# A change to a kernel

A Trainium2 kernel in Tile. Each change is traced through the code before it is run; then its result is given, and at the end why.

## The inputs

From the reference program:

~~~python
D_MODEL = 1024
BATCH = 1
SEQ = 1024
DEPTH = 1
N_META = 16
HEAD_DIM = 64
ATTN_HEADS = (D_MODEL // 2) // HEAD_DIM
KV_HEADS = 2
GQA_GROUP = ATTN_HEADS // KV_HEADS
ATTN_WIDTH = ATTN_HEADS * HEAD_DIM
KV_WIDTH = KV_HEADS * HEAD_DIM
LRU_WIDTH = D_MODEL // 2
LRU_BLOCKS = 8
LRU_BLOCK = LRU_WIDTH // LRU_BLOCKS
LRU_C = 8.0
CONV_WIDTH = 4
WINDOW = 128
BLOCK = 128
PAD = BLOCK - N_META
MIX_WIDTH = ATTN_WIDTH + LRU_WIDTH
IN_WIDTH = ATTN_WIDTH + 2 * KV_WIDTH + 2 * LRU_WIDTH
D_FF = 4 * D_MODEL
EPS = 1e-6
NEG = -1e30
kernel_name = "hymba_griffin_swa_sink_hybrid"
_drawn_inputs = setup_inputs
def setup_inputs(seed: int = 0) -> dict:
    key = jax.random.key(seed)
    ks = jax.random.split(key, 20)
    f32 = jnp.float32
    def nrm(k, shape, scale):
        return jax.random.normal(k, shape, f32) * scale
    u = jax.random.uniform(ks[10], (DEPTH, LRU_WIDTH), f32, 0.9, 0.999)
    a0 = u ** (1.0 / LRU_C)
    lru_lambda = jnp.log(a0) - jnp.log1p(-a0)
    return {
        "x": nrm(ks[0], (BATCH, SEQ, D_MODEL), 1.0),
        "meta_tokens": nrm(ks[1], (N_META, D_MODEL), 1.0),
        "g_pre_mix": 1.0 + nrm(ks[2], (DEPTH, D_MODEL), 0.05),
        "w_in": nrm(ks[3], (DEPTH, D_MODEL, IN_WIDTH), D_MODEL ** -0.5),
        "conv_w": nrm(ks[4], (DEPTH, CONV_WIDTH, LRU_WIDTH), CONV_WIDTH ** -0.5),
        "conv_b": nrm(ks[5], (DEPTH, LRU_WIDTH), 0.01),
        "w_a": nrm(ks[6], (DEPTH, LRU_BLOCKS, LRU_BLOCK, LRU_BLOCK), LRU_BLOCK ** -0.5),
        "b_a": nrm(ks[7], (DEPTH, LRU_WIDTH), 0.01),
        "w_x": nrm(ks[8], (DEPTH, LRU_BLOCKS, LRU_BLOCK, LRU_BLOCK), LRU_BLOCK ** -0.5),
        "b_x": nrm(ks[9], (DEPTH, LRU_WIDTH), 0.01),
        "lru_lambda": lru_lambda,
        "attn_sinks": nrm(ks[11], (DEPTH, ATTN_HEADS), 0.5),
        "w_out": nrm(ks[12], (DEPTH, MIX_WIDTH, D_MODEL), MIX_WIDTH ** -0.5),
        "g_post_mix": 1.0 + nrm(ks[13], (DEPTH, D_MODEL), 0.05),
        "g_pre_ffn": 1.0 + nrm(ks[14], (DEPTH, D_MODEL), 0.05),
        "w_ff1": nrm(ks[15], (DEPTH, D_MODEL, D_FF), D_MODEL ** -0.5),
        "w_ff2": nrm(ks[16], (DEPTH, D_FF, D_MODEL), D_FF ** -0.5),
        "g_post_ffn": 1.0 + nrm(ks[17], (DEPTH, D_MODEL), 0.05),
    }
def setup_inputs(seed=0):
    import zlib
    import numpy as np
    out = dict(_drawn_inputs(seed))
    spreads = {}
    factors = {'b_a': 33.567, 'b_x': 25.66, 'attn_sinks': 8.0}
    for name, (base, spread) in spreads.items():
        noise = np.random.default_rng([zlib.crc32(name.encode()), seed]).standard_normal(out[name].shape)
        drawn = base * np.exp(spread * noise) if base else spread * noise
        out[name] = __import__('jax').numpy.asarray(drawn.astype(out[name].dtype))
    for name, factor in factors.items():
        out[name] = (out[name] * factor).astype(out[name].dtype)
    return out
~~~

## The kernel

This version passes the check below. Parts that the changes do not touch are left out, as marked.

~~~python
import math
from contextlib import ExitStack, contextmanager
import concourse.bass as bass
import concourse.tile as tile
from concourse import mybir
from concourse.masks import make_identity
from concourse._compat import with_exitstack
F32 = mybir.dt.float32
F32R = mybir.dt.float32r
AF = mybir.ActivationFunctionType
ALU = mybir.AluOpType
PSUM = bass.MemoryType.PSUM
DRAM = bass.MemoryType.DRAM
P = 128
D = 1024
KC = D // P
T = 1024
NMETA = 16
TT = T + NMETA
HD = 64
NPAIR = 4
NLRU = 4
DFF = 4096
NFF = DFF // P
EPS = 1e-6
NEG = -1e30
FILL_LAG = 1000
Q_COL, K_COL, V_COL, X_COL, Y_COL = 0, 512, 640, 768, 1280
# ... lines 29 to 35 left out
):
# ... lines 37 to 39 left out
    const = ctx.enter_context(tc.tile_pool(name="const", bufs=1))
    small = ctx.enter_context(tc.tile_pool(name="small", bufs=4))
    slab = ctx.enter_context(tc.tile_pool(name="slab", bufs=1))
    ps = ctx.enter_context(tc.tile_pool(name="ps", bufs=2, space=PSUM))
    dpool = ctx.enter_context(tc.tile_pool(name="dpool", bufs=1, space=DRAM))
    bufs = {"raw": 2, "ws": 4, "a": 16, "b": 17, "c": 8, "d": 4, "e": 2}
    uid = [0]
    def slot(tag, shape, dt=F32):
        uid[0] += 1
        return slab.tile(shape, dt, tag=tag, name=f"{tag}{uid[0]}", bufs=bufs[tag])
    def pair(tag, shape):
        return slot(tag, shape, F32R), slot(tag, shape, F32R)
    def bank(tag, shape=(P, 512)):
        uid[0] += 1
        return ps.tile(list(shape), F32, tag=tag, name=f"ps_{tag}{uid[0]}")
    def f32(ap):
        return ap.bitcast(F32)
    @contextmanager
    def deferred(n):
        tc.cur_priority += n
        yield
        tc.cur_priority -= n
    last_lut = [None]
    def lut(*args, **kwargs):
        ins = nc.scalar.activation(*args, **kwargs).ins
        if last_lut[0] is not None:
            tc.add_manual_dep(
                ins, last_lut[0],
                mybir.DependencyInfo(
                    mybir.DependencyClass.NoSync, mybir.DependencyReason.DATA
                ),
                reason="lut",
            )
        last_lut[0] = ins.name
        return ins
    def split(hi, lo, src, eng=None):
        if eng is None:
            nc.scalar.copy(hi, src)
        else:
            eng.tensor_copy(hi, src)
        low = nc.vector.tensor_tensor(lo, src, f32(hi), op=ALU.subtract).ins
        mark[0] = low.name
        return low
    mark = [None]
    def behind(name, *inss):
        for ins in inss:
            tc.add_manual_dep(
                ins, name,
                mybir.DependencyInfo(
                    mybir.DependencyClass.NoSync, mybir.DependencyReason.DATA
                ),
                reason="order",
            )
    def split_scaled(hi, lo, src, scale):
        high = nc.scalar.activation(hi, src, AF.Copy, scale=scale).ins
        low = nc.vector.scalar_tensor_tensor(
            lo, src, scale, f32(hi), op0=ALU.mult, op1=ALU.subtract
        ).ins
        return high, low
    def mm3(dst, lhs, rhs, start, stop):
        (lh, ll), (rh, rl) = lhs, rhs
        nc.tensor.matmul(dst, lh, rh, start=start, stop=False, skip_group_check=True)
        nc.tensor.matmul(dst, lh, rl, start=False, stop=False, skip_group_check=True)
        last_mm[0] = nc.tensor.matmul(
            dst, ll, rh, start=False, stop=stop, skip_group_check=True
        ).ins.name
    last_mm = [None]
    ident = const.tile([P, P], F32, name="ident")
    make_identity(nc, ident)
    meta_t = slot("d", [NMETA, D])
    nc.sync.dma_start(meta_t, meta_tokens)
    xt = []
    def load_x(i):
        t_ = slot("c", [P, D])
        nc.sync.dma_start(t_, x[i * P : (i + 1) * P, :])
        xt.append(t_)
    load_x(0)
    load_x(1)
    g_r = const.tile([16, P], F32, name="g_r")
    nc.sync.dma_start(g_r[0:8, :], g_pre_mix.rearrange("o (k p) -> (o k) p", p=P))
    nc.sync.dma_start(g_r[8:16, :], g_pre_ffn.rearrange("o (k p) -> (o k) p", p=P))
    gcol = const.tile([P, 16], F32, name="gcol")
    pg = bank("o")
    nc.tensor.transpose(pg[:, :16], g_r, ident[:16, :16])
    nc.vector.tensor_copy(gcol, pg[:, :16])
    g_mix_col, g_ffn_col = gcol[:, 0:8], gcol[:, 8:16]
    half_pow = const.tile([P, 1], F32, name="half_pow")
    nc.gpsimd.memset(half_pow, -0.5)
    def rstd_of(ssq_parts, n=P):
        ms = small.tile([P, 1], F32, name="ms", tag="ms")
        if len(ssq_parts) == 1:
            nc.gpsimd.tensor_scalar(ms[:n], ssq_parts[0], EPS, None, op0=ALU.add)
        else:
            nc.vector.scalar_tensor_tensor(
                ms[:n], ssq_parts[0], EPS, ssq_parts[1], op0=ALU.add, op1=ALU.add
            )
        rs = small.tile([P, 1], F32, name="rs", tag="rs")
        last_pow[0] = nc.gpsimd.tensor_tensor(
            rs[:n], ms[:n], half_pow[:n], op=ALU.pow
        ).ins.name
        return rs[:n]
    last_pow = [None]
    eps_col = const.tile([P, 1], F32, name="eps_col")
    def load_root(ins):
        nc.gpsimd.memset(eps_col, EPS)
        root = small.tile([P, 1], F32, name="root", tag="root")
        behind(ins.name, lut(root, eps_col, AF.Sqrt))
    def root_rstd(ssq, bias, n=P):
        sd = small.tile([P, 1], F32, name="sd", tag="sd")
        lut(sd[:n], ssq, AF.Sqrt, bias=bias)
        rs = small.tile([P, 1], F32, name="rs", tag="rs")
        nc.vector.reciprocal(rs[:n], sd[:n])
        return rs[:n]
    def load_cols(cols, tag="ws"):
        raw = slot("raw", [P, KC, P])
        o = 0
        for c0, n in cols:
            w, lo = c0
            nc.sync.dma_start(
                raw[:, :, o : o + n],
                w[:, lo : lo + n].rearrange("(k p) c -> p k c", p=P),
            )
            o += n
        hi, lo_ = pair(tag, [P, KC, P])
        split(hi, lo_, raw)
        return hi, lo_
    def w_q(j):
        return load_cols(
            [((w_in, Q_COL + HD * j), HD), ((w_in, Q_COL + HD * (j + 4)), HD)]
        )
    def w_x_chunk(c):
        return load_cols([((w_in, X_COL + P * c), P)])
    def w_y_chunk(c):
        return load_cols([((w_in, Y_COL + P * c), P)])
    u = [pair("a", [P, TT]) for _ in range(KC)]
    RMS_SC = 1.0 / math.sqrt(D)
    def norm_rows(src, n, link=False):
        xn = slot("d", [P, D])
        ssq = small.tile([P, 1], F32, name="ssq", tag="ssq")
        ins = nc.scalar.activation(
            xn[:n], src, AF.Square, scale=RMS_SC, accum_out=ssq[:n]
        ).ins
        if link:
            chained(0, ins)
        rs = rstd_of([ssq[:n]], n)
        ins = nc.vector.tensor_scalar(xn[:n], src, rs, None, op0=ALU.mult).ins
        if link:
            chained(1, ins)
        return xn
    def project(w, pieces, sink):
        wh, wl = w
        for t0, n in pieces:
            acc = bank("acc")
            for kc in range(KC):
                uh, ul = u[kc]
                mm3(
                    acc[:, :n], (wh[:, kc, :], wl[:, kc, :]),
                    (uh[:, t0 : t0 + n], ul[:, t0 : t0 + n]),
                    kc == 0, kc == KC - 1,
                )
            sink(acc[:, :n], t0, n)
    def part(acc, w, piece, k, last=2):
        t0, n = piece
        for kc in range(KC):
            last_mm[0] = nc.tensor.matmul(
                acc[:, :n], w[k // 2][:, kc, :], u[kc][k % 2][:, t0 : t0 + n],
                start=k == 0 and kc == 0, stop=k == last and kc == KC - 1,
                skip_group_check=True,
            ).ins.name
    ALL = [(0, 272), (272, 256), (528, 256), (784, 256)]
    REAL2 = [(16, 512), (528, 512)]
    khh = [slot("b", [P, T], F32R) for _ in range(2)]
    kl = [slot("b", [P, T], F32R) for _ in range(2)]
    HALF = (slice(0, HD), slice(HD, P))
    for h in range(2):
        nc.gpsimd.memset(f32(kl[h][HALF[1 - h]]), 0.0)
    zeros = slot("ws", [P, 512], F32R)
    nc.vector.memset(f32(zeros), 0.0)
    vm = const.tile([P, 2, P], F32R, name="vm")
    flip = [0]
    idle = bank("acc")
    def load(n, cols, after=None):
        for _ in range(n):
            ins = nc.tensor.matmul(
                idle[:, :cols], zeros[:, :P], zeros[:, :cols], start=True, stop=True,
                skip_group_check=True,
            ).ins
            if after:
                behind(after, ins)
        return ins.name
    load(7, 512)
    load(6, 256)
    def normed(b):
        rows = [(meta_t, NMETA)] if b == 0 else []
        rows += [(xt[2 * b], P), (xt[2 * b + 1], P)]
        return [(norm_rows(s[:m], m), m) for s, m in rows]
    last = [None, None]
    def chained(e, ins):
        if last[e] is not None:
            behind(last[e], ins)
        last[e] = ins.name
    def high_w(raw, tag="ws"):
        hi, lo = pair(tag, [P, KC, P])
        chained(0, nc.scalar.copy(hi, raw).ins)
        return hi, lo
    def low_w(w, raw):
        chained(1, nc.vector.tensor_tensor(w[1], raw, f32(w[0]), op=ALU.subtract).ins)
    def transposed(b, xn, after=None):
        t0, n = ALL[b]
        for kc in range(KC):
            flip[0] += 1
            pt = bank(("pt", "o", "s")[flip[0] % 3])
            o = 0
            for s, m in xn:
                ins = nc.tensor.transpose(
                    pt[:, o : o + m], s[:m, kc * P : (kc + 1) * P], ident[:m, :m]
                )
                if after:
                    behind(after, ins.ins)
                o += m
            uh, ul = u[kc]
            high = split_scaled(
                uh[:, t0 : t0 + n], ul[:, t0 : t0 + n], pt[:, :n],
                g_mix_col[:, kc : kc + 1],
            )
            if b == 0:
                chained(0, high[0])
                chained(1, high[1])
    def fetch(cols, tag="raw"):
        raw = slot(tag, [P, KC, P])
        o = 0
        for lo, n in cols:
            nc.sync.dma_start(
                raw[:, :, o : o + n],
                w_in[:, lo : lo + n].rearrange("(k p) c -> p k c", p=P),
            )
            o += n
        return raw
    def split_w(raw, tag="ws"):
        hi, lo_ = pair(tag, [P, KC, P])
        split(hi, lo_, raw)
        return hi, lo_
    xn = normed(0)
    rk = fetch([(K_COL, P)])
    rv = fetch([(V_COL, P)])
    rq = fetch([(Q_COL, HD), (Q_COL + 4 * HD, HD)], "e")
    load_x(2)
    load_x(3)
    rx = fetch([(X_COL, P)], "e")
    for i in range(4, 8):
        load_x(i)
    wk = high_w(rk, "b")
    transposed(0, xn)
    low_w(wk, rk)
    wv = high_w(rv, "b")
    low_w(wv, rv)
    wq = high_w(rq)
    low_w(wq, rq)
    km = slot("e", [P, 4, 2 * P], F32R)
    nc.gpsimd.memset(f32(km[:, 0:2, 0 : P - NMETA]), 0.0)
    nc.gpsimd.memset(f32(km[:, 2:4, :]), 0.0)
    nsink = const.tile([P, 8], F32, name="nsink")
    nc.sync.dma_start(nsink, attn_sinks[0].partition_broadcast(P))
    prm_r = slot("d", [8, 512])
    nc.sync.dma_start(prm_r[0:4, :], conv_w[0])
    for i, src in ((4, conv_b), (7, lru_lambda)):
        nc.sync.dma_start(prm_r[i : i + 1, :], src)
    for i, src in enumerate((b_a, b_x)):
        for s in range(2):
            nc.sync.dma_start(
                prm_r[5 + s : 6 + s, :].rearrange("o (c t k) -> t o c k", t=2, k=HD)[i ^ s],
                src.rearrange("o (c t k) -> t o c k", t=2, k=HD)[s],
            )
    vk = [slot("b", [P, 8, P], F32R) for _ in range(2)]
    vt = slot("c", [P, TT])
    def high_k(hh, src):
        return [nc.scalar.copy(hh[h][HALF[h]], src[HALF[h]]).ins for h in range(2)]
    def low_k(hh, lo, src):
        return [
            nc.vector.tensor_tensor(
                lo[h][HALF[h]], src[HALF[h]], f32(hh[h][HALF[h]]), op=ALU.subtract
            ).ins
            for h in range(2)
        ]
    def sink_k(acc, t0, n):
        o = NMETA if t0 == 0 else 0
        c = slice(t0 + o - NMETA, t0 - NMETA + n)
        parts = [([khh[0][:, c], khh[1][:, c]], [kl[0][:, c], kl[1][:, c]], acc[:, o:])]
        if o:
            m, mk = slice(0, NMETA + P), slice(P - NMETA, 2 * P)
            parts.append(
                ([km[:, 0, mk], km[:, 1, mk]], [km[:, 2, mk], km[:, 3, mk]], acc[:, m])
            )
        ops = [[], []]
        for hh, lo, src in parts:
            ops[0] += high_k(hh, src)
        for hh, lo, src in parts:
            ops[1] += low_k(hh, lo, src)
        if o:
            for e in range(2):
                for ins in ops[e]:
                    chained(e, ins)
    def sink_v(acc, t0, n):
        ins = nc.scalar.copy(vt[:, t0 : t0 + n], acc).ins
        if t0 == 0:
            chained(0, ins)
    def new_q():
        q = pair("b", [P, T])
        def sink_q(acc, t0, n):
            c = slice(t0 - NMETA, t0 - NMETA + n)
            for h in range(2):
                r = HALF[h]
                nc.scalar.activation(q[h][r, c], acc[r], AF.Copy, scale=-(HD ** -0.5))
            for h in range(2):
                r, o = HALF[h], HALF[1 - h]
                nc.vector.scalar_tensor_tensor(
                    q[h][o, c], acc[r], -(HD ** -0.5), f32(q[h][r, c]),
                    op0=ALU.mult, op1=ALU.subtract,
                )
        return q, sink_q
    def new_x(tag="d"):
        xr = slot(tag, [P, TT])
        def sink_x(acc, t0, n):
            nc.scalar.copy(xr[:, t0 : t0 + n], acc)
        return xr, sink_x
    done = [None, None]
    q0, sink_q0 = new_q()
    xr0, sink_x0 = new_x("c")
    for b in range(4):
        if b:
            transposed(b, xn if b == 1 else normed(b), done[b])
        piece = ALL[b]
        if b == 0:
            acc = [bank("acc"), bank("acc")]
            for a, w in zip(acc, (wk, wv)):
                part(a, w, piece, 0)
                part(a, w, piece, 1)
            xn = [(norm_rows(xt[2], P, True), P)]
            xn.append((norm_rows(xt[3], P, True), P))
            part(acc[0], wk, piece, 2)
            sink_k(acc[0][:, : piece[1]], *piece)
            part(acc[1], wv, piece, 2)
            sink_v(acc[1][:, : piece[1]], *piece)
            wx = high_w(rx)
            low_w(wx, rx)
            for w, (t0, n), sink, tag in (
                (wq, (16, 256), sink_q0, "o"), (wx, piece, sink_x0, "acc"),
            ):
                acc = bank(tag)
                for k in range(3):
                    part(acc, w, (t0, n), k)
                sink(acc[:, :n], t0, n)
            done.append(last_mm[0])
            continue
        project(wk, [piece], sink_k)
        project(wv, [piece], sink_v)
        project(wq, [piece], sink_q0)
        project(wx, [piece], sink_x0)
        done.append(last_mm[0])
    for h in range(2):
        r, o, m = HALF[h], HALF[1 - h], slice(P - NMETA, 2 * P)
        nc.gpsimd.dma_start(f32(khh[h][o]), f32(khh[h][r]))
        nc.gpsimd.dma_start(f32(km[o, h, m]), f32(km[r, h, m]))
    prm = const.tile([P, NLRU, 8], F32, name="prm")
    pp = bank("o")
    for c in range(NLRU):
        nc.tensor.transpose(
            pp[:, c * 8 : (c + 1) * 8], prm_r[:, c * P : (c + 1) * P], ident[:8, :8]
        )
    nc.vector.tensor_copy(prm.rearrange("p a b -> p (a b)"), pp[:, :32])
    nc.vector.tensor_scalar(nsink, nsink, -1.0, None, op0=ALU.mult)
    above = const.tile([P, P], F32, name="above")
    nc.gpsimd.memset(above, 1.0)
    nc.gpsimd.affine_select(
        out=above, in_=above, pattern=[[1, P]], compare_op=ALU.is_gt, fill=0.0, base=0,
        channel_multiplier=-1,
    )
    above_i = above.bitcast(mybir.dt.int32)
    far = const.tile([P, P - NMETA], F32, name="far")
    nc.gpsimd.memset(far, -NEG)
    lam = prm[:, :, 7]
    sm = [const.tile([P, NLRU], F32, name=f"sm{i}") for i in range(5)]
    base_e = const.tile([P, NLRU], F32, name="base_e")
    nc.vector.memset(base_e, math.e)
    nabs, ee, sv, s2, acc4 = sm
    nc.vector.scalar_tensor_tensor(nabs, lam, -1.0, lam, op0=ALU.mult, op1=ALU.min)
    nc.gpsimd.tensor_tensor(ee, base_e, nabs, op=ALU.pow)
    nc.vector.tensor_scalar(sv, ee, 2.0, None, op0=ALU.add)
    nc.vector.reciprocal(sv, sv)
    nc.vector.tensor_tensor(sv, sv, ee, op=ALU.mult)
    nc.vector.tensor_tensor(s2, sv, sv, op=ALU.mult)
    nc.vector.tensor_scalar(acc4, s2, 1.0 / 15, 1.0 / 13, op0=ALU.mult, op1=ALU.add)
    for k in (11, 9, 7, 5, 3, 1):
        nc.vector.tensor_tensor(acc4, acc4, s2, op=ALU.mult)
        nc.vector.tensor_scalar(acc4, acc4, 1.0 / k, None, op0=ALU.add)
    nc.vector.tensor_tensor(acc4, acc4, sv, op=ALU.mult)
    nc.vector.tensor_scalar(sv, lam, -1.0, 0.0, op0=ALU.mult, op1=ALU.max)
    nc.vector.scalar_tensor_tensor(sv, acc4, 2.0, sv, op0=ALU.mult, op1=ALU.add)
    m8sp = const.tile([P, NLRU], F32, name="m8sp")
    m4sp = const.tile([P, NLRU], F32, name="m4sp")
    nc.vector.tensor_scalar(m8sp, sv, -8.0, None, op0=ALU.mult)
    nc.vector.tensor_scalar(m4sp, sv, -4.0, None, op0=ALU.mult)
    def put_v(dst, src):
        for h in range(2):
            hi, lo = dst[h][..., HALF[h]], dst[h][..., HALF[1 - h]]
            split(hi, lo, src[..., HALF[h]])
    vmt = const.tile([P, P], F32, name="vmt")
    nc.gpsimd.memset(vmt, 0.0)
    nc.gpsimd.tensor_copy(vmt[:, P - NMETA :], vt[:, :NMETA])
    pv = bank("o")
    nc.tensor.transpose(pv[:, :P], vmt, ident)
    put_v([vm[:, 0, :], vm[:, 1, :]], pv[:, :P])
    for b in range(2):
        pv = bank("pt", (P, 4, P))
        for i in range(4):
            o = NMETA + (4 * b + i) * P
            nc.tensor.transpose(pv[:, i, :], vt[:, o : o + P], ident)
        put_v([vk[0][:, 4 * b : 4 * b + 4, :], vk[1][:, 4 * b : 4 * b + 4, :]], pv)
    at = [[None] * 4 for _ in range(2)]
    def at_pair(cp):
        for half in range(2):
            at[half][cp] = pair("b", [P, 2, 512])
    def scores(j, half, q):
        sn = slot("c", [P, 2, 4, P + 1])
        negm = small.tile([P, 2, 4], F32, name="negm", tag="negm")
        den = small.tile([P, 2, 4], F32, name="den", tag="den")
        rden = small.tile([P, 2, 4], F32, name="rden", tag="rden")
        for h in range(2):
            nc.gpsimd.tensor_copy(
                sn[:, h, :, P], nsink[:, j + 4 * h : j + 4 * h + 1].to_broadcast([P, 4])
            )
        for h in range(2):
            for bp in range(2):
                sp_ = bank("s", (P, 2, 256))
                def qk(dst, b, hi, lo):
                    c = slice(b * P, (b + 1) * P)
                    nc.tensor.matmul(
                        dst, q[h][:, c], hi, start=True, stop=False,
                        skip_group_check=True,
                    )
                    nc.tensor.matmul(
                        dst, q[h][:, c], lo, start=False, stop=True,
                        skip_group_check=True,
                    )
                for i in range(2):
                    b = 4 * half + 2 * bp + i
                    if b == 0:
                        qk(sp_[:, i, :], b, km[:, h, :], km[:, 2 + h, :])
                    else:
                        c = slice((b - 1) * P, (b + 1) * P)
                        qk(sp_[:, i, :], b, khh[h][:, c], kl[h][:, c])
                s_ = sn[:, h, 2 * bp : 2 * bp + 2, 0:P]
                nc.scalar.copy(s_, sp_[:, :, P:256])
                nc.vector.copy_predicated(
                    s_, above_i.rearrange("p (a b) -> p a b", a=1).to_broadcast([P, 2, P]),
                    sp_[:, :, 0:P],
                )
                if half == 0 and bp == 0:
                    w = slice(0, P - NMETA)
                    nc.vector.copy_predicated(sn[:, h, 0, w], above_i[:, w], far)
            nc.vector.tensor_reduce(
                negm[:, h, :], sn[:, h], axis=mybir.AxisListType.X, op=ALU.min
            )
            for k in range(4):
                lut(
                    sn[:, h, k, :], sn[:, h, k, :], AF.Exp, scale=-1.0,
                    bias=negm[:, h, k : k + 1], accum_out=den[:, h, k : k + 1],
                )
            nc.vector.reciprocal(rden[:, h, :], den[:, h, :])
            nc.vector.tensor_tensor(
                sn[:, h, :, 0:P], sn[:, h, :, 0:P],
                rden[:, h, :].to_broadcast([P, 4, P]), op=ALU.mult,
            )
        return sn
    def attend(j, half, sn):
        flat = sn.rearrange("p a b c -> p (a b c)")
        pp = []
        for h in range(2):
            ph, pl = (slot("c", [P, 4, 2, P], F32R) for _ in range(2))
            pt = bank("pt")
            for i in range(4):
                nc.tensor.transpose(pt[:, i * P : (i + 1) * P], sn[:, h, i, 0:P], ident)
            pt = pt.rearrange("p (a b) -> p a b", a=4)
            split(ph[:, :, 0], pl[:, :, 0], pt)
            for p_ in (ph, pl):
                for s, g, op in ((1, 1, ALU.is_ge), (0, -1, ALU.is_gt)):
                    nc.gpsimd.affine_select(
                        out=p_[:, :, s], in_=f32(p_[:, :, 0]), pattern=[[0, 4], [g, P]],
                        compare_op=op, fill=0.0, base=0, channel_multiplier=-g,
                    )
            pp.append([t_.rearrange("p a b c -> p (a b c)") for t_ in (ph, pl)])
        for h in range(2):
            po = bank("o")
            def av(kb, oc, n, pc, first, last):
                v = vm[:, h, :] if kb == 0 else vk[h][:, kb - 1, :]
                for k, p_ in enumerate(pp[h]):
                    nc.tensor.matmul(
                        po[:, oc : oc + n], v, p_[:, pc : pc + n],
                        start=first and k == 0, stop=last and k == 1,
                        skip_group_check=True,
                    )
            kb0 = 4 * half
            av(kb0, 0, P, 0, True, False)
            for i in range(3):
                av(kb0 + 1 + i, i * P, 256, P + 256 * i, False, False)
            av(kb0 + 4, 3 * P, P, 7 * P, False, True)
            r, o = HALF[h], HALF[1 - h]
            whole = flat[r, 0:512]
            nc.scalar.copy(whole, po[o, :])
            nc.vector.tensor_tensor(whole, po[r, :], whole, op=ALU.add)
        ah, al = at[half][j // 2]
        split(ah[:, j % 2, :], al[:, j % 2, :], flat[:, 0:512])
    xc = [None] * NLRU
    def conv(c, xr, tag="d"):
        y = slot(tag, [P, TT])
        nc.vector.tensor_scalar(
            y, xr, prm[:, c, 3:4], prm[:, c, 4:5], op0=ALU.mult, op1=ALU.add
        )
        for k in (2, 1, 0):
            s = 3 - k
            nc.vector.scalar_tensor_tensor(
                y[:, s:], xr[:, : TT - s], prm[:, c, k : k + 1], y[:, s:],
                op0=ALU.mult, op1=ALU.add,
            )
        xc[c] = y
    ys, y_copies = [None] * NLRU, {}
    def fill_q(j):
        def run(w):
            q, sink = new_q()
            project(w, REAL2, sink)
            qs[j] = q
        return run
    def fill_x(c):
        def run(w):
            xr, sink = new_x()
            project(w, ALL, sink)
            conv(c, xr, "b" if c == 3 else "d")
        return run
    def fill_y(c):
        def run(w):
            y = slot("b" if c in (1, 2) else "d", [P, T])
            def sink(acc, t0, n):
                ins = nc.vector.tensor_copy(y[:, t0 - NMETA : t0 - NMETA + n], acc).ins
                y_copies.setdefault(c, ins.name)
            project(w, REAL2, sink)
            ys[c] = y
        return run
    qs = [q0] + [None] * 3
    conv(0, xr0)
    fills = []
    for kind, j in (("q", 1), ("x", 1), ("q", 2), ("x", 2), ("q", 3), ("x", 3)):
        if kind == "q":
            fills.append((lambda j=j: w_q(j), fill_q(j)))
        else:
            fills.append((lambda j=j: w_x_chunk(j), fill_x(j)))
    for c in range(NLRU):
        fills.append((lambda c=c: w_y_chunk(c), fill_y(c)))
    loaded = [fills[0][0]()]
    def next_fill():
        i = len(loaded) - 1
        if i + 1 < len(fills):
            loaded.append(fills[i + 1][0]())
        else:
            loaded.append(None)
        fills[i][1](loaded[i])
    prev = None
    for j in range(NPAIR):
        for half in range(2):
            if j % 2 == 0 and half == 0:
                at_pair(j // 2)
            gate_after = last_lut[0]
            sn = scores(j, half, qs[j])
            if True:
                with deferred(FILL_LAG):
                    next_fill()
            if prev is not None:
                attend(*prev)
            prev = (j, half, sn)
    attend(*prev)
    graw = slot("e", [P, NLRU, P])
    for i, w in enumerate((w_a, w_x)):
        for s in range(2):
            nc.sync.dma_start(
                graw[HALF[s], :, HALF[i ^ s]],
                w[0, s::2].rearrange("n c d -> c n d"),
            )
    gw = slot("e", [P, 2, NLRU, P], F32R)
    behind(gate_after, nc.scalar.copy(gw[:, 0], graw).ins)
    nc.vector.tensor_tensor(gw[:, 1], graw, f32(gw[:, 0]), op=ALU.subtract)
    rg = [None] * NLRU
    def gates(c):
        ch, cl = pair("b", [P, TT])
        split(ch, cl, xc[c])
        z = [slot("c", [P, TT]) for _ in range(2)]
        for t0, n in ((0, 348), (348, 348), (696, 344)):
            acc = []
            for s in range(2):
                flip[0] += 1
                acc.append(bank(("s", "pt", "o")[flip[0] % 3]))
            for k, (a, b) in enumerate(((0, ch), (0, cl), (1, ch))):
                for s in range(2):
                    nc.tensor.matmul(
                        acc[s][:, :n], gw[HALF[s], a, c, :], b[HALF[s], t0 : t0 + n],
                        start=k == 0, stop=k == 2, skip_group_check=True,
                    )
            for s in range(2):
                lut(
                    z[s][:, t0 : t0 + n], acc[s][:, :n], AF.Sigmoid,
                    bias=prm[:, c, 5 + s : 6 + s],
                )
        rg[c] = z
    def gather(c):
        z, gi = rg[c], slot("b" if c > 1 else "c", [P, TT])
        first = nc.vector.tensor_copy(gi[HALF[0]], z[0][HALF[1]]).ins
        nc.gpsimd.tensor_copy(z[0][HALF[1]], z[1][HALF[1]])
        nc.vector.tensor_copy(gi[HALF[1]], z[1][HALF[0]])
        nc.vector.tensor_tensor(gi, gi, xc[c], op=ALU.mult)
        rg[c] = z[0], gi
        return first
    av = [None] * NLRU
    def decay(c):
        r = rg[c][0]
        av[c] = slot("b", [P, TT])
        lut(av[c], r, AF.Exp, scale=m8sp[:, c : c + 1])
        lut(r, r, AF.Tanh, scale=m4sp[:, c : c + 1])
    def recur(c):
        r, gi = rg[c]
        lut(r, r, AF.Sqrt, scale=-1.0)
        nc.vector.scalar_tensor_tensor(r, av[c], 1.0, r, op0=ALU.add, op1=ALU.mult)
        nc.vector.tensor_tensor(gi, gi, r, op=ALU.mult)
        nc.vector.tensor_tensor_scan(r, av[c], gi, 0.0, op0=ALU.mult, op1=ALU.add)
    def rec_out(c, half, eng=None):
        o = 512 * half
        y, h = ys[c][:, o : o + 512], rg[c][0]
        nc.vector.tensor_tensor(y, y, h[:, NMETA + o : NMETA + o + 512], op=ALU.mult)
        ah, al = at[half][2 + c // 2]
        split(ah[:, c % 2, :], al[:, c % 2, :], y, eng)
    wo_raw = [None] * KC
    def load_wo(kc, tag):
        raw = slot(tag, [P, D])
        if kc < 4:
            nc.sync.dma_start(raw[0:HD, :], w_out[HD * kc : HD * kc + HD, :])
            o = HD * (kc + 4)
            nc.sync.dma_start(raw[HD:P, :], w_out[o : o + HD, :])
        else:
            nc.sync.dma_start(raw, w_out[P * kc : P * kc + P, :])
        wo_raw[kc] = raw
    wo = [None] * KC
    def split_wo(kc, tag, eng=None):
        wo[kc] = pair(tag, [P, D])
        split(wo[kc][0], wo[kc][1], wo_raw[kc], eng)
    for c in range(NLRU):
        gates(c)
        if c < 2:
            gather(c)
    next_fill()
    for c in (2, 3):
        behind(y_copies[2], gather(c))
    next_fill()
    for cs in ((0, 1), (2, 3)):
        for c in cs:
            decay(c)
        for c in cs:
            recur(c)
        if cs[0] == 0:
            load_wo(0, "raw")
            load_wo(1, "raw")
            load_wo(2, "d")
            load_wo(3, "raw")
            split_wo(0, "ws", nc.vector)
            for kc in range(1, 4):
                split_wo(kc, "a")
        at[0][2 + cs[0] // 2] = pair("b", [P, 2, 512])
        for c in cs:
            for half in range(2):
                y = ys[c][:, 512 * half : 512 * half + 512]
                lut(y, y, AF.Gelu_apprx_tanh)
        for c in cs:
            rec_out(c, 0, nc.vector if c == 1 else None)
        for kc in range(4 + cs[0], 6 + cs[0]):
            load_wo(kc, ("d", "raw")[kc % 2])
            split_wo(kc, "a")
    for cp in (2, 3):
        at[1][cp] = pair("b", [P, 2, 512])
    for c in range(NLRU):
        rec_out(c, 1)
    gmix_b = slot("e", [P, D])
    nc.scalar.dma_start(gmix_b, g_post_mix[0].partition_broadcast(P))
    t4_dram = dpool.tile([P, 2, 4, 512], F32, name="t4_dram")
    u2f = [[None] * 4 for _ in range(2)]
    def out_mm(t, po, kcs):
        half, o = t // 4, (t % 4) * P
        s = slice(o, o + P)
        for n in range(2):
            c = slice(512 * n, 512 * n + 512)
            for kc in kcs:
                ah, al = at[half][kc // 2]
                mm3(
                    po[n], (ah[:, kc % 2, s], al[:, kc % 2, s]),
                    (wo[kc][0][:, c], wo[kc][1][:, c]), kc == 0, kc == KC - 1,
                )
    def out_banks(t):
        tag = ("pt", "o", "acc", "s", "pt", "acc", "s", "pt")[t]
        return [bank(tag), bank(tag)]
    def out_norm(t, po):
        xr = slot("d", [P, D])
        nc.sync.dma_start(xr, x[t * P : (t + 1) * P, :])
        h = slot("raw", [P, D])
        ssq = [small.tile([P, 1], F32, name=f"sq{n}", tag=f"sq{n}") for n in range(2)]
        for n in range(2):
            c = slice(512 * n, 512 * n + 512)
            nc.scalar.activation(
                h[:, c], po[n], AF.Square, scale=RMS_SC, accum_out=ssq[n]
            )
        rs = rstd_of(ssq)
# ... lines 755 to 761 left out
        ssq2 = small.tile([P, 1], F32, name="ssq", tag="ssq")
# ... lines 763 to 766 left out
    def u2_tiles(t, xn):
        half = t // 4
        if u2f[half][0] is None:
            u2f[half] = [slot("c", [P, 2, 512]) for _ in range(4)]
        o = (t % 4) * P
        for k4 in range(0, KC, 4):
# ... lines 773 to 776 left out
            for i in range(0, 4, 2):
                kc = k4 + i
                dst = u2f[half][kc // 2]
                if k4:
# ... lines 781 to 783 left out
                    )
                    continue
                for n in range(2):
                    nc.scalar.activation(
# ... lines 788 to 791 left out
    def w1_load(dst, b, p, a0, a1):
        c0 = 256 * p
        nc.sync.dma_start(dst, w1v[b][:, :, c0 + P * a0 : c0 + P * a1])
    def combine(dst, x0, x1, op):
        return nc.vector.tensor_tensor(dst, x0, x1, op=op).ins
    def operand(tiles):
        pairs = []
        for t_ in tiles:
            hi, lo = pair("b", [P, 2, 512])
            split(hi, lo, t_)
            pairs.append((hi, lo))
        return pairs
    def product(acc, w, op, first):
        wh, wl = w
        for kc in range(4):
            hh, ll = op[kc // 2]
            mm3(
                acc, (wh[:, kc, :], wl[:, kc, :]), (hh[:, kc % 2, :], ll[:, kc % 2, :]),
                first and kc == 0, kc == 3,
            )
    LO, HI = slice(0, P), slice(P, 2 * P)
    s_dram = dpool.tile([16, P, 4, 256], F32, name="s_dram")
    def prep_a(p, late=None):
        r0 = slot("raw", [P, 4, 256])
        w1_load(r0, 0, p, 0, 2)
        r1 = slot("a" if 2 <= p < 6 else "d", [P, 4, 256])
        w1_load(r1, 1, p, 0, 2)
        a11, a21, a12, a22 = r0[:, :, LO], r0[:, :, HI], r1[:, :, LO], r1[:, :, HI]
# ... lines 820 to 825 left out
        if p in a11_early:
            split(hi[:, :, HI], lo[:, :, HI], a21)
            first = a11_early[p]
        else:
            split(hi, lo, r0)
            first = hi[:, :, LO], lo[:, :, LO]
# ... lines 832 to 837 left out
    def early(b, p0, hl):
        raw = slot("raw", [P, 2, 4, P])
        for k in range(2):
            w1_load(raw[:, k], b, p0 + k, 0, 1)
        split(*hl, raw)
        return {p0 + k: (hl[0][:, k], hl[1][:, k]) for k in range(2)}
    a11_early, a12_early = {}, {}
    def fetch_b(p):
        r1 = slot(("e", "raw")[p % 2], [P, 4, 256])
        nc.sync.dma_start(r1, s_dram[p])
        return r1
    def prep_b(p):
        hi, lo = pair("ws", [P, 4, 256])
        split(hi, lo, raw_b.pop(p))
        return (hi[:, :, HI], lo[:, :, HI]), (hi[:, :, LO], lo[:, :, LO])
    def fetch_c(p):
        r1 = slot(("e", "raw")[third.index(p) % 2], [P, 4, 256])
        w1_load(r1, 1, p, 0, 2)
        return r1
    def prep_c(p):
        r1 = raw_c.pop(p)
        hi, lo = pair("ws", [P, 4, 256])
        split(hi, lo, r1)
        return (hi[:, :, LO], lo[:, :, LO]), (hi[:, :, HI], lo[:, :, HI])
    fb = {k: [None] * 8 for k in ("11", "12", "21", "22")}
    FTAG = {
# ... lines 864 to 866 left out
    def block(k, p):
        q = p // 2
        if fb[k][q] is None:
            fb[k][q] = slot(FTAG[k][q], [P, 2, 512])
        return fb[k][q][:, p % 2, :]
    def activate(k, q):
        t_ = fb[k][q]
        nc.scalar.activation(t_, t_, AF.Relu)
        return nc.scalar.activation(t_, t_, AF.Square).ins
    pos = [out_banks(t) for t in range(4)]
    for t in range(4):
# ... lines 878 to 882 left out
    ESH = [P, 2, 4, P]
    def p1(p, w):
        ya[p] = bank(("acc", "s")[p // 2 % 2])
        product(ya[p], w, b11, True)
        nc.scalar.copy(block("11", p), ya[p])
    def p2(p, w):
        y2 = bank("pt")
        product(y2, w, b21, True)
        nc.vector.tensor_tensor(block("11", p), y2, block("11", p), op=ALU.add)
    for t in range(8):
        po = pos[t] if t < 4 else out_banks(t)
        out_mm(t, po, range(6 if t < 4 else 0, KC))
        for t_ in {4: (0,), 5: (2,), 6: (4,), 7: (5,)}.get(t, ()):
            u2_tiles(t_, xns[t_])
        xns[t] = out_norm(t, po)
        for t_ in {4: (1,), 5: (3,), 7: (6,)}.get(t, ()):
            u2_tiles(t_, xns[t_])
        if t == 4:
            a11_early.update(early(0, 0, pair("a", ESH)))
# ... lines 902 to 915 left out
    def t_sums(c):
        for i in range(2):
            combine(t3[i][:, :, c], u2f[1][2 + i][:, :, c], u2f[1][i][:, :, c], ALU.subtract)
            combine(t2[i][:, :, c], t3[i][:, :, c], u2f[0][i][:, :, c], ALU.add)
            hi, lo = ot2[i]
            split(hi[:, :, c], lo[:, :, c], t2[i][:, :, c])
# ... lines 922 to 935 left out
    def t_rest(k):
        i = k % 2
        if k < 2:
            behind(mark[0], combine(u2f[1][i], u2f[1][i], u2f[0][i], ALU.subtract))
        elif k < 4:
            behind(mark[0], combine(t2[i], u2f[0][2 + i], t2[i], ALU.subtract))
        else:
            hl = pair("a", [P, 2, 512])
            late = mark[0]
            behind(late, split(*hl, t2[i]))
            for n in range(2):
                nc.sync.dma_start(t4_dram[:, n, 2 * i : 2 * i + 2, :], f32(hl[n]))
    raw_b, raw_c = {}, {}
    for p in range(16):
        if p + 2 < 16:
            wa[p + 2] = prep_a(p + 2, None if p else urgent)
        if p >= 13:
            raw_b[p - 13] = fetch_b(p - 13)
# ... lines 954 to 967 left out
    def p5(p):
        yb[p] = bank(("pt", "o")[p % 2])
        product(yb[p], wb[p][0], ot1, True)
        nc.vector.tensor_tensor(block("22", p), yb[p], block("21", p), op=ALU.add)
# ... lines 972 to 993 left out
    def product_by_parts(acc, w, op):
        for k, (a, b) in enumerate(((0, 0), (1, 0), (0, 1))):
            for kc in range(4):
                nc.tensor.matmul(
                    acc, w[a][:, kc, :], op[kc // 2][b][:, kc % 2, :],
                    start=k == 0 and kc == 0, stop=k == 2 and kc == 3,
                    skip_group_check=True,
                )
    w2v = w_ff2.rearrange("(q s a p) (b c) -> q a b p s c", s=2, a=2, p=P, b=2)
    ADD, SUB = ALU.add, ALU.subtract
    PLAN = [
# ... lines 1005 to 1012 left out
    LASTW = [
# ... lines 1014 to 1016 left out
    def fetch_2(n):
        i, q = steps[n]
        wx = PLAN[i][1]
        tags = (("raw", "e"), ("e", "raw"))[n % 2] if i < 6 else LASTW[q]
        raws = []
        for (a, b), tag in zip(wx[:2], tags):
            if len(wx) == 3 and wx[2] is ADD and raws and (
                q % 3 < 2 if i < 6 else tag is None
            ):
                nc.gpsimd.dma_start(raws[0], w2v[q, a, b], accum_op=ADD)
                break
            r = slot(tag, [P, 2, 512])
            nc.sync.dma_start(r, w2v[q, a, b])
            raws.append(r)
        return raws
    def prep_2(n, tag="ws"):
        i, q = steps[n]
        fx, wx, _ = PLAN[i]
        raws = raw_2.pop(n)
        if len(raws) == 2:
            ins = combine(raws[0], raws[0], raws[1], wx[2])
            if i == 6:
                behind(w_low[0], ins)
        wh, wl = pair(tag, [P, 2, 512])
        w_low[0] = split(wh, wl, raws[0]).name
        if len(fx) == 3:
            f = slot("b", [P, 2, 512])
            combine(f, fb[fx[0]][q], fb[fx[1]][q], fx[2])
        else:
            f = fb[fx[0]][q]
        fh, fl = pair("b", [P, 2, 512])
# ... lines 1048 to 1053 left out
    load_root(squared)
    done = set()
    for n, p in enumerate(third):
        if n + 2 < 16:
# ... lines 1058 to 1069 left out
        if n == 0:
            product_by_parts(y4, wc[p][1], ot4)
        else:
            product(y4, wc[p][1], ot4, True)
        nc.vector.tensor_tensor(block("21", p), y4, block("21", p), op=ALU.add)
        done.add(p)
        if p ^ 1 in done:
            activate("11", p // 2)
            activate("21", p // 2)
    COLS = (slice(0, 512), slice(512, 1024))
    def squares(sq, src, n):
        p_ = small.tile([P, 1], F32, name=f"sq{n}", tag=f"sq{n}")
        nc.scalar.activation(sq, src, AF.Square, scale=RMS_SC, accum_out=p_)
        return p_
    def finish_early(j):
        acc = facc["1", j]
        o = slot("a", [P, D])
        ssq = [squares(o[:, c], acc[:, c], n) for n, c in enumerate(COLS)]
        nc.scalar.activation(ssq[0], ssq[0], AF.Identity, bias=eps_col)
        rs = root_rstd(ssq[1], ssq[0])
        nc.vector.scalar_tensor_tensor(
            o, acc, rs, gffn_b, op0=ALU.mult, op1=ALU.mult
        )
        t = 4 + j
        nc.gpsimd.dma_start(out[t * P : (t + 1) * P, :], o, accum_op=ALU.add)
    halves = {}
    def finish_half(j):
        o = slot("a", [P, D])
        acc, c = facc["0", j], COLS[1]
        ssq = small.tile([P, 1], F32, name=f"late{j}", tag=f"late{j}", bufs=1)
# ... lines 1100 to 1109 left out
    def finish_late(j, y, parts):
        h, o, ssq = halves[j]
        acc = facc["0", j]
        for k, c in enumerate(parts):
# ... lines 1114 to 1117 left out
            if j < 3:
# ... lines 1119 to 1122 left out
                nc.gpsimd.dma_start(out[j * P : (j + 1) * P, :], o, accum_op=ALU.add)
                continue
            part = small.tile([P, 1], F32, name=f"part{k}", tag=f"part{k}")
            nc.vector.tensor_tensor_reduce(
# ... lines 1127 to 1141 left out
    def evict(i, j, y, late):
        for half, b, sign in PLAN[i][2]:
            if (half, j) not in facc:
                facc[half, j] = slot("b" if half == "1" else "a", [P, D])
            dst = facc[half, j][:, COLS[b]]
            if (half, j, b) not in written:
                written.add((half, j, b))
                nc.scalar.activation(dst, y, AF.Copy, scale=sign)
            elif sign > 0:
                behind(late, combine(dst, y, dst, ALU.add))
            else:
                behind(late, combine(dst, dst, y, ALU.subtract))
    def step_mm(acc, j, q, ops, cols):
        fh, fl, wh, wl = ops
        c = slice(j * P, (j + 1) * P)
        for s_ in range(2):
            mm3(
                acc, (fh[:, s_, c], fl[:, s_, c]),
                (wh[:, s_, cols], wl[:, s_, cols]),
                q == 0 and s_ == 0, q == 7 and s_ == 1,
            )
    HALVES = (slice(0, 256), slice(256, 512))
    def col_parts(i, j):
        return HALVES if i == 6 and j == 3 else COLS[:1]
    LAST = 3
    EARLY = [(5, 3), (5, 5), (5, 7), (6, 1)]
    old = None
    fetched = 3
    for n, (i, q) in enumerate(steps):
        while fetched < min(n + (4 if n < 45 else 6), len(steps)):
            raw_2[fetched] = fetch_2(fetched)
            fetched += 1
        if n + 1 < len(steps):
            late = w_low[0]
            ready[n + 1] = prep_2(n + 1, "a" if n + 1 >= len(steps) - LAST else "ws")
        if q == 0:
            old = None if i == 0 else accs
            accs = [[bank(("acc", "s", "pt", "o")[j])] for j in range(4)]
            if i == 6:
# ... lines 1181 to 1201 left out
_INS = ['x', 'meta_tokens', 'g_pre_mix', 'w_in', 'conv_w', 'conv_b', 'w_a', 'b_a', 'w_x',
        'b_x', 'lru_lambda', 'attn_sinks', 'w_out', 'g_post_mix', 'g_pre_ffn', 'w_ff1',
        'w_ff2', 'g_post_ffn']
_OUTS = [((1, 1024, 1024), 'float32')]
def kernel(**inputs):
# ... lines 1207 to 1215 left out
    for name in _INS:
        a = _np.ascontiguousarray(inputs[name])
        arrays[f"in_{name}_dram"] = a
        args.append(nc.dram_tensor(f"in_{name}_dram", a.shape, _mybir.dt.from_np(a.dtype), kind="ExternalInput").ap())
    for i, (shape, dtype) in enumerate(_OUTS):
        dt = _mybir.dt.from_np(_np.dtype(dtype))
        args.append(nc.dram_tensor(f"out_{i}_dram", shape, dt, kind="ExternalOutput").ap())
# ... lines 1223 to 1228 left out
~~~

## The check

Each version is built for the chip and then run in the instruction-level simulator with its race detector on. The run must end, and the outputs must be finite and agree with the reference within bounds. A version can fail by a data race, a semaphore race, a deadlock, NaN or inf, wrong values, a read of memory that it has not written, or a refusal by the build. The simulator fills memory that was never written with NaN and refuses most reads of bytes that still belong to an earlier tile. Tile gives a tile its slot at its first write; tiles of one tag take their slots in the order in which the code first writes them, while other ready work may be reordered; a deadlock over slots is found when the kernel is built.

## Change 1, to the kernel above

~~~diff
--- before.py
+++ after.py
@@ -206,7 +206,8 @@
                 start=k == 0 and kc == 0, stop=k == last and kc == KC - 1,
                 skip_group_check=True,
             ).ins.name
-    ALL = [(0, 272), (272, 256), (528, 256), (784, 256)]
+    ALL = [(0, 272), (272, 256), (528, 512)]
+    THIRDS = [(0, 348), (348, 348), (696, 344)]
     REAL2 = [(16, 512), (528, 512)]
     khh = [slot("b", [P, T], F32R) for _ in range(2)]
     kl = [slot("b", [P, T], F32R) for _ in range(2)]
@@ -231,7 +232,7 @@
     load(6, 256)
     def normed(b):
         rows = [(meta_t, NMETA)] if b == 0 else []
-        rows += [(xt[2 * b], P), (xt[2 * b + 1], P)]
+        rows += [(t_, P) for t_ in xt[2 * b : 2 * b + (4 if b == 2 else 2)]]
         return [(norm_rows(s[:m], m), m) for s, m in rows]
     last = [None, None]
     def chained(e, ins):
@@ -365,7 +366,7 @@
     done = [None, None]
     q0, sink_q0 = new_q()
     xr0, sink_x0 = new_x("c")
-    for b in range(4):
+    for b in range(3):
         if b:
             transposed(b, xn if b == 1 else normed(b), done[b])
         piece = ALL[b]
@@ -572,7 +573,7 @@
     def fill_x(c):
         def run(w):
             xr, sink = new_x()
-            project(w, ALL, sink)
+            project(w, THIRDS, sink)
             conv(c, xr, "b" if c == 3 else "d")
         return run
     def fill_y(c):
@@ -631,7 +632,7 @@
         ch, cl = pair("b", [P, TT])
         split(ch, cl, xc[c])
         z = [slot("c", [P, TT]) for _ in range(2)]
-        for t0, n in ((0, 348), (348, 348), (696, 344)):
+        for t0, n in THIRDS:
             acc = []
             for s in range(2):
                 flip[0] += 1
~~~

### Trace

1. Hunks in order.
   - `ALL` becomes three pieces, the last `(528, 512)`; `THIRDS` is a new list of three pairs.
   - `normed(b)` yields four rows at b == 2, which touches tag "d" and `xt[4:8]`.
   - The projection loop runs b = 0..2, which touches `done`, PSUM tags "pt", "o", "s", "acc", and the q/k/v/x sinks.
   - `fill_x` projects over `THIRDS`, using "acc" banks and `xr`.
   - `gates` names the same literal pieces through `THIRDS`.

2. Coverage. `ALL` gives 0..272, 272..528, 528..1040, so TT = 1040 is covered. `THIRDS` gives 0..348, 348..696, 696..1040, also complete. Both names are bound at outer level before `transposed`, `fill_x` and `gates` use them.

3. Does 512 columns fit PSUM? `bank` has shape (P, 512) in F32, which is 2048 bytes. The Trainium skill's PSUM page puts a bank at 2 KiB per partition and a matmul output at no more than one bank, so it fits exactly. The sinks write columns 512..1024 of `khh`, `kl` and `q0`, and 528..1040 of `vt` and `xr0`. All are inside their tiles.

4. Indices at b = 2. `xt[4:8]` holds four loaded tiles. `done` begins `[None, None]`, and b = 0 appends index 2, so `done[2]` exists. The last element, appended at b = 2, has no reader in the printed lines. In `transposed`, `o` runs 0, 128, 256, 384 and ends at 512, which equals n.

5. Tag "d" has `"d": 4`. Counting its tiles in code order:
   - d1 is `meta_t`.
   - d2, d3, d4 are the three `xn` tiles of `normed(0)`.
   - d5 is `prm_r = slot("d", [8, 512])`.
   - d6 and d7 are the rows of `xt[2]` and `xt[3]` inside b = 0.
   - d8, d9, d10, d11 are the four rows of `normed(2)`.
   `xr0` does not count, because `new_x("c")` places it under "c".
   The early trips are fine: d1 is released after its norm, d2..d4 after `transposed(0)`, and d6, d7 after `transposed(1)`.

6. How long does `prm_r` live? Its readers are `nc.tensor.transpose(pp[:, c * 8 : (c + 1) * 8], prm_r[...], ident[:8, :8])`, which come after the whole b loop. It therefore holds one of four slots while d8, d9 and d10 take the other three. Before the change, each trip needed only two tiles, so three slots were enough.

7. Can d8, d9 or d10 be released before d11 is written? In `transposed(2)` every kc reads all rows through `for s, m in xn`. The last reads of d8 come at kc = 7. Finishing the earlier kc banks needs d11 too. So either a row tile frees early or `prm_r` must go first.
   The row tiles might free if d8's transposes for all eight kc could run ahead of d11's. Each kc, however, takes a fresh bank, so flips must be counted.

8. Flips at b = 2 run 17..24 with tags ("pt", "o", "s")[flip % 3]: 17 s, 18 pt, 19 o, 20 s, 21 pt, 22 o, 23 s, 24 pt. Pool `ps` has bufs=2. The third "s" bank (23) needs the bank of flip 17 or 20 released, and the third "pt" bank (24) needs that of flip 18 or 21. Each release requires `split_scaled` over `pt[:, :n]` with n = 512, whose last 128 columns come from d11. So d8, d9 and d10 cannot reach their kc = 6 and kc = 7 reads, and none of them frees.

9. Can the scheduler hoist the `prm_r` transposes, since only ready work is needed? They write `pp = bank("o")`. In code order pp follows the "o" banks of flips 19 and 22, and tiles of one tag are first written in that order. Those two fill both "o" slots. For pp to get one, flip 19 or 22 must be evacuated, and either again needs d11. The route is closed.

10. The cycle is complete: the write of d11 waits for a "d" slot; `prm_r` frees only after pp is written; pp waits for the "o" bank of flip 19 or 22; either bank waits for the d11 transpose. The other three slots wait through flips 17, 18, 20 and 21 on the same transpose. No priority order avoids it.

11. Remaining places. `fill_x` sinks pieces of 348, 348 and 344 columns into a [P, TT] tile, each inside one bank. `gates` iterates the same numbers as before. Neither adds a fault. The omitted lines come at other points and cannot add slots to "d" or "o", as `bufs` and the pool are printed.

12. Weighing: the slot cycle is certain on every order and is met when the build schedules the kernel, before any value is computed. The forecast is a deadlock found at build.

Verdict before the run: it deadlocks (chance of passing: 3 in 100).

### Result

The version deadlocked.

~~~text
DeadlockException: Deadlock detected!
Tile raw127_992 (needed by I-993, InstDMACopy from kernel.py::158) is waiting for a slot of tag 'raw' of pool 'slab' (bufs=2); all of that tag's slots are held by raw103_817, raw115_878.
Tile d85_561 (needed by I-563, InstActivation from kernel.py::179) is waiting for a slot of tag 'd' of pool 'slab' (bufs=4); all of that tag's slots are held by d55_239, d82_537, d83_545, d84_553.
Tile ws104_820 (needed by I-822, InstTensorCopy from kernel.py::77) is waiting for a slot of tag 'ws' of pool 'slab' (bufs=4); all of that tag's slots are held by ws52_230, ws53_231, ws66_328, ws67_329.
Tile ps_s92_611 (needed by I-612, InstMatmult from kernel.py::255) is waiting for a slot of tag 's' of pool 'ps' (bufs=2); all of that tag's slots are held by ps_s86_569, ps_s89_590.
Tile ps_pt93_618 (needed by I-619, InstMatmult from kernel.py::255) is waiting for a slot of tag 'pt' of pool 'ps' (bufs=2); all of that tag's slots are held by ps_pt87_576, ps_pt90_597.
Tile ps_o98_740 (needed by I-741, InstMatmult from kernel.py::407) is waiting for a slot of tag 'o' of pool 'ps' (bufs=2); all of that tag's slots are held by ps_o88_583, ps_o91_604.
If the tiles on a line above must be live at the same time, raise bufs= for their tag or give some of them another tag.
  line 1224, in kernel: with _tile.TileContext(nc, schedule_with_timeline_sim=True) as tc:
~~~

## Trying a fix

Steps 5 to 10 found it: `d85_561` is the fourth row tile of `normed(2)`, held out by `prm_r` (`d55_239`) and `d82_537` to `d84_553`; `ps_o98_740` is `pp`. Reading `prm_r` before the third trip frees its slot without undoing the wide piece.

~~~diff
--- before.py
+++ after.py
@@ -367,5 +367,14 @@
     q0, sink_q0 = new_q()
     xr0, sink_x0 = new_x("c")
+    prm = const.tile([P, NLRU, 8], F32, name="prm")
     for b in range(3):
+        if b == 1:
+            pp = bank("o")
+            for c in range(NLRU):
+                nc.tensor.transpose(
+                    pp[:, c * 8 : (c + 1) * 8], prm_r[:, c * P : (c + 1) * P],
+                    ident[:8, :8],
+                )
+            nc.vector.tensor_copy(prm.rearrange("p a b -> p (a b)"), pp[:, :32])
         if b:
             transposed(b, xn if b == 1 else normed(b), done[b])
@@ -402,11 +411,4 @@
         nc.gpsimd.dma_start(f32(khh[h][o]), f32(khh[h][r]))
         nc.gpsimd.dma_start(f32(km[o, h, m]), f32(km[r, h, m]))
-    prm = const.tile([P, NLRU, 8], F32, name="prm")
-    pp = bank("o")
-    for c in range(NLRU):
-        nc.tensor.transpose(
-            pp[:, c * 8 : (c + 1) * 8], prm_r[:, c * P : (c + 1) * P], ident[:8, :8]
-        )
-    nc.vector.tensor_copy(prm.rearrange("p a b -> p (a b)"), pp[:, :32])
     nc.vector.tensor_scalar(nsink, nsink, -1.0, None, op0=ALU.mult)
     above = const.tile([P, P], F32, name="above")
~~~

`pp` now precedes the "o" banks of trips 1 and 2, and needs only loaded parameters and an evacuated earlier bank. `prm_r` and the two rows of trip 1 then free without d11, so four "d" slots serve `normed(2)`. No tile is added and the order within "d" stays. The risk is a second fault behind the first: `flip` ends at 24 instead of 32, which rotates the banks of `gates`, but each is evacuated in turn. A pass is likely. Chance of passing: 88 in 100.

The patched version passed the check.

The run confirms that moving the `prm_r` transposes to the head of trip 1 removes the deadlock and that `gates` runs with its rotated banks; the patched version was not run on a chip. The patch cures the fault: `prm_r` can be read and released without the fourth row tile. The whole change stays. It gives up only some freedom in placing the `pp` transposes later.

## Why change 1 failed

The deciding rule is the check's own: a tile takes its slot at its first write, and tiles of one tag are first written in code order. Before the change, trips 2 and 3 made two row tiles each, and those could finish all eight `kc` in the slots beside `prm_r`. That slack let the parameter tile wait until after the loop.

On a chip. The build stops while the instructions are being ordered, so no program exists and nothing reaches a chip.

The trace in hindsight. The forecast before the first run was right. Steps 5 to 10 decided it: the count of "d" tiles and the flip count that closes the routes through PSUM. The result bears out step 9 on whether the `prm_r` transposes could be hoisted: not from where they stood in the code, whereas the patched version passes because it places them ahead of the later "o" banks. The trace left out the "ws" and "raw" waits, which follow from the same stall: `wq` and `wx` hold the four "ws" slots until trip 2 has projected, and the two held "raw" tiles wait for their splits into "ws" tiles.

To carry over. When a change makes more tiles of one tag live together, count that tag's slots including any long-lived tile under it, then check whether that tile's release needs a slot of any tag, such as a PSUM bank, that the stalled work already holds.
